# A change to a kernel

A Trainium2 kernel in raw Bass. Each change is traced through the code before it is run; then its result is given, and at the end why.

## The inputs

From the reference program:

~~~python
D_MODEL = 1024
BATCH = 1
SEQ = 512
DEPTH = 1
SB_HEADS = 8
SB_HEAD_DIM = 64
SB_WIDTH = SB_HEADS * SB_HEAD_DIM
SB_BLOCK = 128
GLA_HEADS = 4
GLA_DK = 64
GLA_DV = 128
GLA_KW = GLA_HEADS * GLA_DK
GLA_VW = GLA_HEADS * GLA_DV
GLA_RANK = 16
GLA_TAU = 16.0
GLA_CHUNK = 64
D_FF = 2816
CONV_WIDTH = 3
EPS = 1e-6
IN_SIZES = (SB_WIDTH, SB_WIDTH, SB_WIDTH,
            GLA_KW, GLA_KW, GLA_VW, GLA_VW,
            GLA_RANK,
            D_MODEL, D_MODEL)
IN_TOTAL = sum(IN_SIZES)
DEPTH_2 = 2
N_MIXERS = 2
N_A_LAYERS = (DEPTH_2 + 1) // 2
N_B_LAYERS = DEPTH_2 // 2
CHUNK = 128
GATE_WIDTH = D_MODEL
GATE_GROUPS = 8
GATE_GROUP_DIM = GATE_WIDTH // GATE_GROUPS
WINDOW_DILATIONS = ((128, 1), (512, 4), (2048, 16))
N_DIL_GROUPS = len(WINDOW_DILATIONS)
ATT_HEADS = 8
HEAD_DIM = 64
ATT_WIDTH = ATT_HEADS * HEAD_DIM
N_BUCKETS = 32
MAX_EXACT = N_BUCKETS // 2
REL_MAX_DISTANCE = max(w for w, _ in WINDOW_DILATIONS)
D_FF_2 = 4 * D_MODEL
NEG_INF = -1e30
def setup_inputs(seed=0):
    out = dict(first_inputs(seed))
    for name, value in second_inputs(seed + 1).items():
        if name != "x":
            out[name + "_2"] = value
    return out
def setup_inputs(seed=0):
    import zlib
    import numpy as np
    out = dict(_drawn_inputs(seed))
    spreads = {}
    factors = {'b_gate': 8.0,
     'b_alpha': 2.968,
     'gla_norm_g': 6.777,
     'norm_ffn_g': 3.176,
     'conv_b': 8.0,
     'a_ln_g_2': 2.889,
     'a_ln_b_2': 7.053}
    for name, (base, spread) in spreads.items():
        noise = np.random.default_rng([zlib.crc32(name.encode()), seed]).standard_normal(out[name].shape)
        drawn = base * np.exp(spread * noise) if base else spread * noise
        out[name] = __import__('jax').numpy.asarray(drawn.astype(out[name].dtype))
    for name, factor in factors.items():
        out[name] = (out[name] * factor).astype(out[name].dtype)
    return out
~~~

## The kernel

This version passes the check below. Parts that the changes do not touch are left out, as marked.

~~~python
import math
from contextlib import ExitStack
import numpy as np
import concourse.bass as bass
from concourse import mybir
F32 = mybir.dt.float32
F32R = mybir.dt.float32r
ALU = mybir.AluOpType
ACT = mybir.ActivationFunctionType
AX = mybir.AxisListType.X
P = 128
T = 512
D = 1024
KD = D // P
# ... lines 15 to 147 left out
        self.eng, self.sem, self.n, self.i, self.step = eng, sem, 0, None, 0
# ... lines 149 to 159 left out
def build(nc, wst, gaw, xT, prm, cst, wup, wsT, bs, rb, onehot, fdram, out):
    es = ExitStack()
    with es:
        def sb(name, shape, dt=F32, st=es):
            return st.enter_context(nc.sbuf_tensor(name, shape, dt))
        def sem(name):
            return es.enter_context(nc.semaphore(name))
# ... lines 167 to 174 left out
        ident, ones = con[:, 0, :], con[:, 1, :]
        onesr = sb("onesr", [P, P], F32R)
# ... lines 177 to 179 left out
        with ExitStack() as m1:
            ssr = sb("ssr", [P, 2, T], F32R, m1)
        sq = sb("sq", [P, 2, T])
        rtmp = sb("rtmp", [P, T])
        ssum = sb("ssum", [P, T])
# ... lines 185 to 187 left out
        def bank(b, n=1):
            return PS[:, b * T:(b + n) * T]
# ... lines 190 to 278 left out
                return sqk[:, 2 * k, :], sqk[:, 2 * k + 1, :]
            return osr[:, 2 * (k - 2), :], osr[:, 2 * (k - 2) + 1, :]
        def stick(x):
            return stk[:, x, :]
        def keep(x):
            return stk[:, 3 + x, :]
        def stick_and_keep(x, c):
            return stk[:, x:x + 4:3, c]
        def weights_pair(x):
            return (sw[:, 2, :], sw[:, 5, :]) if x == 0 else (sw[:, 3, :], sw[:, 4, :])
        def turned_bank(p, x):
            return bank(5, 3) if x and p < 3 else bank(2, 3)
        def products_bank(p, x):
            return bank((2, 3)[x] if p < 3 else (7, 2)[x])
        def bias_of(p):
            return (bias_a if p < 2 else bias_b)[:, 2 * (p % 2):2 * (p % 2) + 2, :]
        def part_bank(m):
            return bank(PART_BANKS.get(m, (A0["dilout"] + m) % 2))
        def up_bank(m):
            return bank(UP_BANKS.get(m, (A0["up10"] + m) % 2))
        def half_cols(half):
            return slice(half * T // 2, (half + 1) * T // 2)
        def half_bank(half):
            return bank((A0["down11"] + KD - 1 + half) % 2)[:, 0:T // 2]
        def half_tiles(half):
            return range(half * NT // 2, (half + 1) * NT // 2)
        def mixed_halves(g):
            return bank(2 + 2 * (g % 2), 2).rearrange("p (t h c) -> p t h c", h=2, c=P)
        def out_pair(j):
            return orr[j][:, 0, :], orr[j][:, 1, :]
        def step_bank(n):
            return bank(4 + n % 2).rearrange("p (x c) -> p x c", x=2)
        def logit_half(n):
            return bank(2, 2).rearrange("p (x h c) -> p x h c", x=2, h=2)[:, :, n % 2, :]
        def bank_logits_done(n):
            return n + 1 if n >= PAIRED else n - n % 2 + 2
        def sum_halves():
            both = bank(6)[:, 0:2 * P].rearrange("p (x h d) -> p x h d", x=2, h=2)
            return both[:, :, 0, :], both[:, :, 1, :]
        def step_out(n):
            p, part, t = step_of(n)
            o = oA[:, t, p, 0:DEN] if part else oB[:, 3 - t, p, 0:DEN]
            return o.rearrange("p (x d) -> p x d", x=2)
        def first_col(n):
            return P if step_of(n)[1:] == (1, 0) else 0
        def weigh(eng, p, parts):
            return [eng.tensor_tensor(o, o, cAB[:, k, :, p, :].unsqueeze(3).to_broadcast([P, NT, 2, DH]), ALU.mult)
                    for k, o in ((k, tile[:, :, p, 0:DEN].rearrange("p t (x d) -> p t x d", d=DH)) for k, tile in parts)]
        def hl(tile, k):
            return tile[:, 0, k, :], tile[:, 1, k, :]
        s_raw = [sem("raw0_loaded"), sem("raw1_loaded")]
        s_hi = sem("unit_hi_done")
        s_split = sem("unit_split_done")
        s_unit = sem("unit_multiplied")
        s_par = sem("params_loaded")
        s_h0 = [sem(f"h{m}_loaded") for m in range(KD)]
        s_gld = sem("decay_weights_loaded")
        s_gaz = sem("decay_weights_zeroed")
        s_gah = sem("decay_weights_hi_done")
        s_gas = sem("decay_weights_split")
        s_gam = sem("decay_rows_multiplied")
        s_fld = [sem("unit0_first_half_loaded"), sem("unit1_first_half_loaded")]
        s_fhi = sem("first_half_hi_done")
        s_fsp = sem("first_half_split")
        s_pin = sem("decay_inputs_loaded")
        s_con = sem("constants_made")
        s_wz = sem("warm_up_zeroed")
        s_cst = sem("constants_loaded")
        s_free = sem("acc_bank_free")
        s_xhi = sem("x_hi_done")
        s_x = sem("x_split_done")
        s_sqd = sem("square_done")
        s_ss = sem("square_summed")
        s_ssp = sem("square_sums_split")
        s_nmm = sem("mean_square_multiplied")
        s_nsq = sem("rms_done")
        s_rb = sem("inverse_rms_done")
        s_rbb = sem("inverse_rms_spread")
        s_r = sem("operand_split_done")
        s_dch = sem("vector_chain")
# ... lines 359 to 364 stand in the diff
        s_goc = sem("gla_outputs_half_copied")
        s_gdn = sem("gla_outputs_normed")
        s_yad = sem("branches_added")
        s_lnd = sem("v_normalized")
        s_srs = sem("sb_restarts_made")
        s_gpe = sem("gla_multiplied")
        s_gdv = sem("gla_vector_done")
        s_gac = sem("gla_scalar_done")
        s_gpo = sem("gla_masked")
        s_sqk = sem("sb_qk_split")
        s_spe = sem("sb_multiplied")
        s_svs = sem("sb_values_split")
        s_sbk = sem("sb_stick_and_keep_done")
        s_sgs = sem("sb_gate_sigmoid_done")
        s_spo = sem("sb_masked")
        s_swt = sem("sb_weights_done")
        s_swh = sem("sb_weights_hi_done")
        s_swl = sem("sb_weights_split")
        s_swp = sem("sb_output_halves_swapped")
        s_sob = sem("sb_output_copied")
        s_sig = sem("gate_sigmoid_done")
        s_cv = sem("conv_done")
        s_ge = sem("gelu_done")
        s_gns = sem("gain_products_done")
        s_gnc = sem("gain_roots_done")
        s_cts = sem("token_sums_multiplied")
        s_ctr = sem("token_rms_done")
        s_ctk = sem("token_inverse_rms_done")
        s_csp = sem("token_inverse_rms_spread")
        s_h2 = sem("first_block_normed")
        s_cac = sem("v_gelu_done")
        s_agg = sem("v_statistics_done")
        s_lns = sem("v_deviation_done")
        s_vhi = sem("v_hi_done")
        s_wsm = sem("position_sums_multiplied")
        s_bs2 = sem("position_bias_done")
        s_wsr = sem("position_weights_split")
        s_grw = sem("spatial_gate_rows_done")
        s_uhi = sem("gated_hi_done")
        s_spa = sem("positions_mixed")
        s_sgv = sem("positions_evicted")
        s_gu = sem("u_gelu_done")
        s_cpo = sem("position_weights_masked")
        s_cld = sem("position_inputs_loaded")
        s_ms = sem("relu_squared")
        s_dld = sem("bias_inputs_loaded")
        s_fst = sem("bias_rows_stored")
        s_bld = sem("bias_loaded")
        s_bhi = sem("bias_weights_split")
        s_boh = sem("bias_one_hot_rounded")
        s_bmm = sem("bias_rows_multiplied")
        s_bdv = sem("bias_rows_copied")
        s_dqk = sem("dilated_qk_split")
        s_dtv = sem("dilated_v_transposed")
        s_dvs = sem("dilated_v_split")
        s_dlo = sem("dilated_logits_multiplied")
        s_dof = sem("dilated_outputs_copied")
        s_min = sem("dilated_maxima_compared")
        s_mex = sem("merge_factors_done")
        s_fac = sem("first_merge_factors_ready")
        s_pmr = sem("first_pairs_merged")
        s_mrg = sem("dilated_merged")
        s_dop = sem("dilated_projection_part")
        s_otr = sem("dilated_outputs_transposed")
        s_dtr = sem("dilated_transposed")
        s_dpv = sem("dilated_values_multiplied")
        s_dad = sem("dilated_bias_added")
        s_dlg = sem("dilated_logits_done")
        s_dco = sem("dilated_outputs_half_copied")
        s_dac = sem("dilated_exp_done")
        s_dhi = sem("dilated_probs_hi_done")
        s_dsp = sem("dilated_probs_split")
        s_perm = sem("dilated_rows_permuted")
        s_out = sem("out_stored")
        s_fin = sem("out_ready")
        s_half = sem("last_half_multiplied")
        block = es.enter_context(nc.Block())
        def gla_out(x):
            return bank((5, 2)[x], 2).rearrange("p (t h c) -> p t h c", h=2, c=P)
        def sbank(x, n):
# ... lines 445 to 456 left out
        def _(sp):
# ... lines 458 to 467 left out
            sp.dma_start(con[:, :, :], cst[:, 0:2 * P].rearrange("p (a b) -> p a b", a=2)).then_inc(s_cst, 16)
# ... lines 469 to 484 left out
        def _(pe):
# ... lines 486 to 492 left out
            def x_tile(k):
                return xhi[:, k, :], xlo[:, k, :]
            def dense(u, a, groups, xs, i=None, us=0, as_=0, tick=None, banks=(0, 1), free=False):
                flat = [(g, t) for g, ts in enumerate(groups) for t in ts]
                for n, (g, (j, t, k)) in enumerate(flat):
                    if n == 0 or flat[n - 1][1][0] != j:
                        unit_ready(u + j, i, us)
                    first = n == 0 or flat[n - 1][0] != g
                    end = n + 1 == len(flat) or flat[n + 1][0] != g
                    if first and not free:
                        acc_wait(a + g - (len(banks) - 2), i, as_)
                    ins = mm3(pe, bank(banks[(a + g) % len(banks)]), w_tile((u + j) % SLOTS, t), xs(k), first, end)
                    if n + 1 == len(flat) or flat[n + 1][1][0] != j:
                        ins.then_inc(s_unit, 1)
                    if tick and n % 2:
                        tick(n // 2)
            def full(n_units):
                return [[(j, k, k) for k in range(UT)] for j in range(n_units)]
            def fresh(xs, made, count):
                def tile(k):
                    pe.wait_ge(made, count + k + 1)
                    return xs(k)
                return tile
            def two_units(u, a, xs, early, own=None):
                for ks in (range(early), range(early, UT)):
                    for j in range(2):
                        if ks[0] == 0:
                            unit_ready(u + j)
                            if own is None:
                                acc_wait(a + j)
                        for k in ks:
                            ins = mm3(pe, bank(own[j] if own else (a + j) % 2), w_tile((u + j) % SLOTS, k), xs(k), k == 0, k == UT - 1)
                        if ks[-1] == UT - 1:
                            ins.then_inc(s_unit, 1)
            def loop(name, turns, nu, groups, xs, made, count, before=None, done=0, early=0, own=None):
                u, a, g = U0[name], A0[name], len(groups)
                assert nu % SLOTS == 0 and g % 2 == 0 and done % g == 0
                if done:
                    pass
                elif early:
                    two_units(u, a, fresh(xs, made, count), early, own)
                    if own:
                        pe.wait_ge(s_free, a)
                    dense(u, a + 2, groups[2:], xs, free=own is not None)
                else:
                    dense(u, a, groups[:1], fresh(xs, made, count))
                    if before:
                        norm(before)
                        dense(u, a + 1, groups[1:2], xs)
                        dense(u, a + 2, groups[2:3], xs, banks=(THIRD_BANK,) * 2, free=True)
                        dense(u, a + 3, groups[3:], xs)
                    else:
                        dense(u, a + 1, groups[1:], xs)
                with pe.Fori(max(1, done // g), turns, 1) as i:
                    dense(u, a, groups, xs, i, nu, g)
            def over_partitions(o, hi_, lo_):
                pe.matmul(o, onesr[:, :], hi_, start=True, stop=False)
                return pe.matmul(o, onesr[:, :], lo_, start=False, stop=True)
            def norm(name):
                pe.wait_ge(s_ssp, N0[name])
                over_partitions(bank(7), ssr[:, 0, :], ssr[:, 1, :]).then_inc(s_nmm, 1)
            pe.wait_ge(s_wz, 1)
            for _ in range(WARM):
                pe.matmul(bank(7), sq[:, 0, 0:P], sq[:, 0, :], start=True, stop=True)
            for j, k in START_PRODUCTS:
                if j == "ga":
                    if k == 0:
                        pe.wait_ge(s_gas, 1)
                    pe.wait_ge(s_xhi, k + 1)
                    pe.matmul(bank(GA_BANK), ga_weights(k), xhi[:, k, :], start=k == 0, stop=False)
                    pe.wait_ge(s_x, k + 1)
                    ins = pe.matmul(bank(GA_BANK), ga_weights(k), xlo[:, k, :], start=False, stop=k == KD - 1)
                    if k == KD - 1:
                        ins.then_inc(s_gam, 1)
                else:
                    if k == 0:
                        pe.wait_ge(s_fsp, j + 1)
                    if k == KD // 2:
                        unit_ready(j)
                    ins = mm3(pe, bank(START_BANKS.get(j, A0["gla"])), w_tile(j, k), x_tile(k), k == 0, k == KD - 1)
# ... lines 573 to 581 stand in the diff
                if p:
                    pe.wait_ge(s_gdv, 4)
                else:
                    pe.wait_ge(s_free, A0["ga"] + 1)
                pe.matmul(bank(7), wu[:, p * P:(p + 1) * P], ga[:, :], start=True, stop=True).then_inc(s_gdm, 1)
            def turn(p):
                pe.wait_ge(s_free, A0["gla"] + GLA_UNITS.index(("vb", p)) + 1)
                pe.wait_ge(s_gdc, 3 * p + 3)
                if p:
                    pe.wait_ge(s_gdv, 8)
                    pe.wait_ge(s_gac, 2)
                for n, src in enumerate((gt[:, 7, :], gf[:, 2, :], gf[:, 3, :])):
                    for t in range(NT):
                        ins = pe.transpose(bank(2 + n)[:, t * P:(t + 1) * P], src[:, t * P:(t + 1) * P], ident)
                    ins.then_inc(s_gpe, 1)
                for t in range(NT):
                    c = slice(t * P, (t + 1) * P)
                    mm3_heads(pe, [(bank(5 + x)[:, c], (gqk[r, 2, c], gqk[r, 3, c]), (gqk[r, 0, c], gqk[r, 1, c]))
                                   for x, r in enumerate(HEAD_ROWS)], t == 0, (s_gpe,) if t == NT - 1 else ())
            def states(p):
                pe.wait_ge(s_gdv, 8 * p + 3)
                for x in range(2):
                    for n in range(7):
                        r = slice(64 * (n % 2), 64 * (n % 2) + 64)
                        c = slice((n // 2) * P, (n // 2 + 1) * P)
                        ins = mm3(pe, sbank(x, n),
                                  (gtok[r, 0, c], gtok[r, 1, c]), (gtok[r, 2 + 2 * x, c], gtok[r, 3 + 2 * x, c]),
                                  n < 2, True, skip_group_check=True)
                    ins.then_inc(s_gpe, 1)
            def outputs(p, q):
                if q < 2:
                    pe.wait_ge(s_gdv, 8 * p + 5 + q)
                    for t in range(NT):
                        c = slice(t * P, (t + 1) * P)
                        both = gla_out(q)[:, t, :, :]
                        pe.matmul(both, gtok[:, 2 + 2 * q, c], gatr[:, 2 * q:2 * q + 2, c], start=t % 2 == 0, stop=False,
                                  skip_group_check=True)
                        pe.matmul(both[:, 0, :], gtok[:, 3 + 2 * q, c], gatr[:, 2 * q, c], start=False, stop=True, skip_group_check=True)
                for n in range(1, 8) if q == 3 else ():
                    c = slice(n * GCH, (n + 1) * GCH)
                    half = slice((n % 2) * GCH, (n % 2 + 1) * GCH)
                    for x, r in enumerate(HEAD_ROWS):
                        pe.matmul(gla_out(x)[:, n // 2, :, half], gstr[r, 0, n, :], gqk[r, 0:2, c], start=False, stop=False,
                                  skip_group_check=True)
                    for x, r in enumerate(HEAD_ROWS):
                        ins = pe.matmul(gla_out(x)[:, n // 2, 0, half], gstr[r, 1, n, :], gqk[r, 0, c], start=False, stop=True,
                                        skip_group_check=True)
                        if n == 7:
                            ins.then_inc(s_gpe, 1)
            def norms(p):
                for x in range(2):
                    pe.wait_ge(s_gdv, 8 * p + 7 + x)
                    over_partitions(bank(5 + x), gatr[:, 2 * x, :], gatr[:, 2 * x + 1, :]).then_inc(s_gpe, 1)
            before = None
            for what, p in GLA_PLAN:
                if (what, p) in GLA_UNITS:
                    n = GLA_UNITS.index((what, p))
                    tick = None
                    if before == "outputs":
                        tick = lambda q: outputs(p_before, q)
                    if n in START_BANKS and n > 1:
                        dense(U0["gla"] + n, A0["gla"] + n, full(1), x_tile, banks=(START_BANKS[n],) * 2, free=True,
                              tick=lambda q: start_norm() if q == 0 else None)
                    elif n in BEHIND_START:
                        if BEHIND_START[n]:
                            pe.wait_ge(s_free, BEHIND_START[n])
                        dense(U0["gla"] + n, A0["gla"] + n, full(1), x_tile, free=True,
                              tick=lambda q: decay(0) if n == 3 and q == 0 else None)
                    elif n > 1:
                        dense(U0["gla"] + n, A0["gla"] + n, full(1), x_tile, tick=tick)
                elif what == "decay":
                    if p:
                        decay(p)
                elif what == "turn":
                    turn(p)
                elif what == "states":
                    states(p)
                elif what == "norms":
                    norms(p)
                before, p_before = what, p
# ... lines 662 to 743 left out
            def token_sums():
                pe.wait_ge(s_ss, S0["ffout"] + 2 * KD)
                for n, src in enumerate((ssum2, ssum)):
                    for t in range(NT):
                        ins = pe.matmul(bank(7)[:, NT * n + t:NT * n + t + 1], src[:, t * P:(t + 1) * P], ones[:, 0:1],
# ... lines 749 to 794 left out
            for n in range(2):
                ins = over_partitions(bank(4 + n), wsr[:, 0, 4 * n:4 * n + 4, :], wsr[:, 1, 4 * n:4 * n + 4, :])
# ... lines 797 to 821 left out
            def last_sums(half):
                tiles = half_tiles(half)
                for part, (made, count, src) in enumerate(((s_ss, S0["down11"] + KD - 1, ssum),
                                                           (s_sqd, S0["down11"] + KD + half, sq[:, (KD - 1) % 2, :]))):
                    pe.wait_ge(made, count)
                    for t in tiles:
                        ins = pe.matmul(bank(7)[:, t:t + 1], src[:, t * P:(t + 1) * P], ones[:, 0:1], start=part == 0 and t == tiles[0],
                                        stop=part == 1, skip_group_check=True)
                ins.then_inc(s_nmm, 1)
# ... lines 831 to 1002 left out
        def _(act):
# ... lines 1004 to 1012 left out
            def x_hi(m, xn, g, sn, i=None, s=0, mi=None):
                hm = h[:, m, :]
                if sn >= 2:
                    act.wait_ge(s_ss, at(sn - 1, i, s))
# ... lines 1017 to 1022 left out
            def rms(name):
                act.wait_ge(s_nmm, N0[name] + 1)
# ... lines 1025 to 1059 left out
            act.wait_ge(s_gam, 1)
# ... lines 1061 to 1150 left out
            with act.Fori(0, 2, 1) as i:
                for m in range(4):
# ... lines 1153 to 1156 left out
                    act.wait_ge(s_ss, at(sn, i, 8))
# ... lines 1158 to 1209 left out
            def mlp(layer, g):
                for half in range(2):
# ... lines 1212 to 1236 left out
                    else:
# ... lines 1238 to 1246 left out
                        def last_rms(half):
                            t = half_tiles(half)
                            act.wait_ge(s_nmm, N0["down11"] + 1 + half)
                            act.activation(rtok[:, t[0]:t[-1] + 1], bank(7)[:, t[0]:t[-1] + 1], ACT.Sqrt, bias=eps[:, 0:1],
                                           scale=1.0 / D).then_inc(s_nsq, 1)
                        act.wait_ge(s_ss, S0[dn] + KD - 2)
# ... lines 1253 to 1297 left out
                attend(tick)
            for m in range(KD):
                if m == 1:
                    hi(U0["dilout"] + 3)
                act.wait_ge(s_free, A0["dilout"] + 4 + m + 1)
                x_hi(m, None, G_MLP2 + 1, S0["dilout"] + m)
            hi(U0["up10"])
            hi(U0["up10"] + 1)
            rms("dilout")
            mlp(1, None)
        @block.vector
        def _(dve):
            chain = Chain(dve, s_dch)
            def lo(u, i=None, s=0):
                n = u + LOOK
                if n >= NU:
                    return
                dve.wait_ge(s_hi, at(n + 1, i, s))
                dve.tensor_tensor(wlo[:, n % SLOTS, :], raw[:, n % 2, :], whi[:, n % SLOTS, :].bitcast(F32),
                                  ALU.subtract).then_inc(s_split, 1)
            def x_lo(m, xn, g, i=None, s=0, mi=None):
                dve.wait_ge(s_xhi, at(xn + 1, i, s))
                gain = par[:, 8 * g + m:8 * g + m + 1] if mi is None else par[:, bass.ds(mi + 8 * g, 1)]
                dve.scalar_tensor_tensor(xlo[:, m, :], h[:, m, :], gain, xhi[:, m, :].bitcast(F32), ALU.mult,
                                         ALU.subtract).then_inc(s_x, 1)
            def sums_split(name):
                dve.wait_ge(s_ss, S0[name] + KD)
                split(ssr[:, 0, :], ssr[:, 1, :], ssum[:, :], s_ssp)
            def inverse_rms(name):
                dve.wait_ge(s_nsq, N0[name] + 1)
                dve.reciprocal(rbc[:, :], rtmp[:, :]).then_inc(s_rb, 1)
                dve.wait_ge(s_rb, N0[name] + 1)
            def split(hi_, lo_, src, sem_=None):
                chain(dve.tensor_copy(hi_, src))
                ins = dve.tensor_tensor(lo_, src, hi_.bitcast(F32), ALU.subtract)
                if sem_ is None:
                    chain(ins)
                else:
                    ins.then_inc(sem_, 1)
            def residual(name, turns, nu, ng, g, own=None):
                u, a = U0[name], A0[name]
                step = nu // ng
                def group(m, b, i=None):
                    for j in range(m * step, (m + 1) * step):
                        lo(u + j, i, nu)
                    dve.wait_ge(s_unit, at(u + (m + 1) * step, i, nu))
                    hm = h[:, at(m, i, ng), :]
                    dve.tensor_tensor(hm, hm, bank(b), ALU.add).then_inc(s_free, 1)
                    if g is not None:
                        x_lo(m if i is None else i * ng + m, X0[name] + m, g, i, ng, None if i is None else i * ng + m)
                if own:
                    for m in range(ng):
                        group(m, own[m] if m < len(own) else (a + m) % 2)
                with dve.Fori(1 if own else 0, turns, 1) as i:
                    for m in range(ng):
                        group(m, (a + m) % 2, i)
            def rows(u, a, dst, i=None, us=0, b=None):
                dve.wait_ge(s_unit, at(u + 1, i, us))
                dve.tensor_tensor(dst, bank(a % 2 if b is None else b), rbc[:, :], ALU.mult).then_inc(s_free, 1)
            dve.memset(sq[:, :, :], 0.0).then_inc(s_wz, 1)
            dve.wait_ge(s_par, 16)
            def first_sum(m):
                dve.wait_ge(s_sqd, m + 1)
                if m == 1:
                    dve.tensor_tensor(ssum[:, :], sq8[:, 0, :], sq8[:, 1, :], ALU.add).then_inc(s_ss, 2)
                else:
                    dve.wait_ge(s_ss, m)
                    dve.tensor_tensor(ssum[:, :], ssum[:, :], sq8[:, m, :], ALU.add).then_inc(s_ss, 1)
            for what, m in START_ORDER:
                if what == "ga":
                    dve.wait_ge(s_gah, 1)
                    dve.tensor_tensor(ga_weights()[:, :, GA:2 * GA], gaf[:, :, :], ga_weights()[:, :, 0:GA].bitcast(F32),
                                      ALU.subtract).then_inc(s_gas, 1)
                elif what == "x":
                    x_lo(m, m, G_MIX)
                else:
                    c = START_HALVES[what == "second"]
                    dve.wait_ge(s_hi if what == "second" else s_fhi, m + 1)
                    dve.tensor_tensor(wlo[:, m, c], raw[:, m, c], whi[:, m, c].bitcast(F32),
                                      ALU.subtract).then_inc(s_split if what == "second" else s_fsp, 1)
# ... lines 1378 to 1388 stand in the diff
            def normed(f):
                dve.wait_ge(s_gac, f + 1)
                o = o_gla[:, f, :]
                chain(dve.reciprocal(grm[:, f, :], grm[:, f, :]))
                dve.scalar_tensor_tensor(o, o, par[:, C_GG + f:C_GG + f + 1], grm[:, f, :], ALU.mult, ALU.mult).then_inc(s_gdn, 1)
            def outputs(p):
                for x in range(2):
                    dve.wait_ge(s_goc, 2 * p + x + 1)
                    o = o_gla[:, 2 * p + x, :]
                    o4 = o.rearrange("p (t c) -> p t c", c=P)
                    chain(dve.tensor_tensor(o4, gla_out(x)[:, :, 1, :], o4, ALU.add))
                    chain(dve.tensor_tensor(gatt[:, x, :], o, o, ALU.mult))
                    split(gatr[:, 2 * x, :], gatr[:, 2 * x + 1, :], gatt[:, x, :], s_gdv)
            before = None
            for what, p in DVE_GLA_PLAN:
                E = 11 * p
                if (what, p) in GLA_UNITS:
                    n = GLA_UNITS.index((what, p))
                    if n:
                        lo(U0["gla"] + n)
                    dst = gate(p) if what == "gate" else gf[:, ("q", "k", "va", "vb").index(what), :]
                    rows(U0["gla"] + n, A0["gla"] + n, dst, b=START_BANKS.get(n))
                elif what == "cumulate":
                    if p == 0:
                        dve.wait_ge(s_pin, 32)
                    ba = par[:, C_BA + p:C_BA + p + 1]
                    dve.wait_ge(s_gad, 2 * p + 1)
                    chain(dve.tensor_scalar(gt[:, 0, :], bank(7), ba, 0.0, ALU.add, ALU.min))
                    chain(dve.tensor_tensor(gt[:, 0, :], gt[:, 0, :], gt[:, 1, :], ALU.subtract))
                    cum = gt[:, 2, :]
                    dve.tensor_tensor_scan(cum, smask[:, :], gt[:, 0, :], 0.0, ALU.mult, ALU.add).then_inc(s_gdc, 1)
                    dve.wait_ge(s_gdc, 3 * p + 1)
                    c3 = cum.rearrange("p (n c) -> p n c", c=GCH)
                    lastc = c3[:, :, GCH - 1:GCH].to_broadcast([P, 8, GCH])
                    dve.tensor_tensor(gt[:, 3, :].rearrange("p (n c) -> p n c", c=GCH), lastc, c3, ALU.subtract).then_inc(s_gdc, 1)
                elif what == "scale":
                    dve.wait_ge(s_gad, 2 * p + 2)
                    dve.wait_ge(s_free, A0["gla"] + GLA_UNITS.index(("k", p)) + 1)
                    chain(dve.scalar_tensor_tensor(gt[:, 0, :], gf[:, 0, :], DH ** -0.5, gt[:, 4, :], ALU.mult, ALU.mult))
                    split(gqk[:, 0, :], gqk[:, 1, :], gt[:, 0, :])
                    chain(dve.tensor_tensor(gt[:, 1, :], gf[:, 1, :], gt[:, 5, :], ALU.mult))
                    split(gqk[:, 2, :], gqk[:, 3, :], gt[:, 1, :])
                    dve.tensor_tensor(gt[:, 7, :], gf[:, 1, :], gt[:, 6, :], ALU.mult).then_inc(s_gdc, 1)
                elif what == "turn":
                    for n in range(3):
                        dve.wait_ge(s_gpe, E + 1 + n)
                        split(gtok[:, 2 * n, :], gtok[:, 2 * n + 1, :], bank(2 + n), s_gdv)
                    for x in range(2):
                        dve.wait_ge(s_gpe, E + 4 + x)
                        dve.tensor_copy(gatt[:, x, :], bank(5 + x)).then_inc(s_gat, 1)
                elif what == "states":
                    for x in range(2):
                        r = slice(64 * x, 64 * x + 64)
                        dve.wait_ge(s_gpe, E + 6 + x)
                        for n in range(1, 8):
                            ds = sbank(x, n - 1)[r, :]
                            if n == 1:
                                chain(dve.tensor_copy(gst[r, 1, :], ds))
                            else:
                                chain(dve.scalar_tensor_tensor(gst[r, n, :], gst[r, n - 1, :], gt[r, 4, n * GCH - 1:n * GCH], ds,
                                                               ALU.mult, ALU.add))
                    split(gstr[:, 0, 1:8, :], gstr[:, 1, 1:8, :], gst[:, 1:8, :], s_gdv)
                    for x in range(2):
                        dve.wait_ge(s_gpo, 2 * p + x + 1)
                        split(gatr[:, 2 * x, :], gatr[:, 2 * x + 1, :], gatt[:, x, :], s_gdv)
                elif what == "normed":
                    normed(p)
                if before == "outputs":
                    outputs(p_before)
                before, p_before = what, p
            def qk(u, a, p, which=(0, 1), ahead=True):
                for j in which:
                    if ahead:
                        lo(u + j)
                    dve.wait_ge(s_unit, u + j + 1)
                    if p:
                        dve.wait_ge(s_spe, 6 * p - 3)
                    dst = sq[:, j, :]
                    dve.scalar_tensor_tensor(dst, bank((a + j) % 2), DH ** -0.5 if j == 0 else 1.0, rbc[:, :], ALU.mult,
                                             ALU.mult).then_inc(s_free, 1)
                    dve.wait_ge(s_free, a + j + 1)
                    split(sqk[:, 2 * j, :], sqk[:, 2 * j + 1, :], dst, s_sqk)
# ... lines 1471 to 1486 left out
            for p in range(4):
# ... lines 1488 to 1519 left out
                if p == 3:
                    split(*ogla_pair(2), o_gla[:, 2, :], s_r)
                    dve.wait_ge(s_spe, E + 3)
                    for k in range(2):
                        split(*ogla_pair(k), o_gla[:, k, :], s_r)
                lo(u + SB_G)
                if p == 3:
                    gate_rows()
                    split(*ogla_pair(3), o_gla[:, 3, :], s_r)
# ... lines 1529 to 1546 left out
            for j in range(KD):
# ... lines 1548 to 1552 left out
                if j == 2:
                    dve.wait_ge(s_sob, 3)
                    for k in range(3):
                        split(xhi[:, k, :], xlo[:, k, :], o_sb[:, k, :], s_r)
# ... lines 1557 to 1562 left out
                if j >= 4:
                    lo(u)
                    for m in range(2):
                        f = 2 * j + m - KD
                        dve.wait_ge(s_yad, f + 1)
                        split(yr[:, 0, f, :], yr[:, 1, f, :], yf[:, m, :], s_r)
                if j == 2:
                    output(3)
                    split(xhi[:, 3, :], xlo[:, 3, :], swapped[:, :], s_r)
# ... lines 1572 to 1578 left out
            def hidden_tile(m, i=None):
# ... lines 1580 to 1596 left out
                split(hid[:, 0, k, :], hid[:, 1, k, :], gl[:, m, :], s_r)
# ... lines 1598 to 1613 left out
            split(wsr[:, 0, :, :], wsr[:, 1, :, :], wsf[:, :, :], s_wsr)
# ... lines 1615 to 1690 left out
            def mlp(layer, g):
                for half in range(2):
# ... lines 1693 to 1697 left out
                    def up_split(m, i=None):
                        dve.wait_ge(s_ms, at(k0 + m + 1, i, 4))
                        k = m if i is None else i * 4 + m
                        split(mh[:, 0, k, :], mh[:, 1, k, :], ms[:, m % 2, :], s_r)
# ... lines 1702 to 1706 left out
                    if layer == 0:
                        for m in range(first):
                            up_unit(m, bank(THIRD_BANK if m == 2 else (A0[up] + m) % 2))
                            if m == 5 and half == 0:
# ... lines 1711 to 1715 left out
                                split(b_hi, b_lo, groups, s_bhi)
# ... lines 1717 to 1756 left out
            def out_of_bank(k):
# ... lines 1758 to 1774 left out
                split(dqk[:, o, 2 * j, :], dqk[:, o, 2 * j + 1, :], dst, s_dqk)
# ... lines 1776 to 1808 left out
            def outputs_split(j, b):
# ... lines 1810 to 1812 left out
                split(o_hi, o_lo, b3, s_r)
# ... lines 1814 to 1832 left out
            def attend(tick):
# ... lines 1834 to 1845 left out
                if tick in V_SPLIT_AT:
# ... lines 1847 to 1850 left out
                    split(dvt[:, v % 3, 0, :], dvt[:, v % 3, 1, :], bank(7), s_dvs)
# ... lines 1852 to 1905 left out
        def _(pool):
            chain = Chain(pool, s_pch)
            def sum_squares(name, tiles=KD):
                for m in range(tiles):
                    n = S0[name] + m
                    pool.wait_ge(s_sqd, n + 1)
                    if m == 0:
                        ins = pool.tensor_copy(ssum[:, :], sq[:, 0, :])
                    else:
                        pool.wait_ge(s_ss, n)
                        ins = pool.tensor_tensor(ssum[:, :], ssum[:, :], sq[:, n % 2, :], ALU.add)
                    ins.then_inc(s_ss, 1)
# ... lines 1918 to 1948 left out
            for m in range(KD):
                for n, dst in ((2 * m, ssum), (2 * m + 1, ssum2)):
# ... lines 1951 to 1953 left out
                    else:
                        pool.wait_ge(s_ss, S0["ffout"] + n - 1)
                        ins = pool.tensor_tensor(dst[:, :], dst[:, :], sq[:, n % 2, :], ALU.add)
                    ins.then_inc(s_ss, 1)
# ... lines 1958 to 1992 left out
def constants():
    keep = np.tile((np.arange(T) % GCH != 0).astype(np.float32), (P, 1))
    one = np.ones((P, P), np.float32)
# ... lines 1996 to 2067 left out
~~~

## The check

Each version is built for the chip and then run in the instruction-level simulator with its race detector on. The run must end, and the outputs must be finite and agree with the reference within bounds. A version can fail by a data race, a semaphore race, a deadlock, NaN or inf, wrong values, a read of memory that it has not written, or a refusal by the build. The simulator fills memory that was never written with NaN and refuses most reads of bytes that still belong to an earlier tile.

## Change 1, to the kernel above

~~~diff
--- before.py
+++ after.py
@@ -359,6 +359,7 @@
         s_ach = sem("scalar_chain")
         s_pch = sem("pool_chain")
         s_gat = sem("gla_scores_copied")
+        s_fss = sem("first_square_sums_split")
         s_gdm = sem("decay_multiplied")
         s_gdc = sem("decay_vector_done")
         s_gad = sem("decay_scalar_done")
@@ -573,9 +574,8 @@
                     if k == KD - 1:
                         ins.then_inc(s_unit, 1)
             def start_norm():
-                pe.wait_ge(s_cst, 16)
-                pe.wait_ge(s_ss, KD)
-                pe.matmul(bank(7), ones, ssum[:, :], start=True, stop=True).then_inc(s_nmm, 1)
+                pe.wait_ge(s_fss, 1)
+                over_partitions(bank(7), ssr[:, 0, :], ssr[:, 1, :]).then_inc(s_nmm, 1)
             def decay(p):
                 if p == 0:
                     pe.wait_ge(s_pin, 32)
@@ -1378,11 +1378,13 @@
                 for n in SUMS_BEHIND.get((what, m), ()):
                     first_sum(n)
             lo(2 - LOOK)
+            dve.wait_ge(s_cst, 16)
+            chain(dve.tensor_copy(onesr[:, :], ones))
             for n in range(5, KD):
                 first_sum(n)
+            dve.wait_ge(s_ss, KD)
+            split(ssr[:, 0, :], ssr[:, 1, :], ssum[:, :], s_fss)
             lo(0)
-            dve.wait_ge(s_cst, 16)
-            chain(dve.tensor_copy(onesr[:, :], ones))
             inverse_rms("start")
             dve.wait_ge(s_gam, 1)
             dve.tensor_tensor(ga[:, :], bank(GA_BANK)[0:2 * GA, :], rbc[0:2 * GA, :], ALU.mult).then_inc(s_free, 1)
~~~

### Trace

1. The diff, hunk by hunk.
 - Hunk 1 adds the semaphore `s_fss`.
 - Hunk 2 changes `start_norm` on PE. The waits on `s_cst` and `s_ss` go, as does the fp32 product of `ones` and `ssum`. In their place come a wait on `s_fss` >= 1 and two fp32r products, `onesr` by `ssr[:, 0, :]` and by `ssr[:, 1, :]`, into bank 7, incrementing `s_nmm`.
 - Hunk 3, on DVE, moves the `s_cst` wait and the `onesr` copy ahead of sums 5 to 7. It then adds a wait on `s_ss` >= 8 and a split of `ssum` into `ssr`, before `lo(0)`.

2. Hunk 1: does the name or the count matter? `s_fss` gets one increment, from the last instruction of `split(..., s_fss)`, and one PE wait for 1. No loop repeats it. About a hundred names are listed against the 256 hardware semaphores on the core, of which some are reserved. Closed.

3. Sum count: `first_sum(1)` adds 2 to `s_ss`, and m = 2 to 7 add 1 each. Before m = 2 the wait is 2; before m = 7 it is 7; at the end the count is 8 = KD. `dve.wait_ge(s_ss, KD)` is met by DVE's own last sum, so the split reads a finished `ssum`.

4. `split`: `chain(dve.tensor_copy(hi_, src))` writes `ssr[:, 0, :]`. The subtract then reads it back and writes `ssr[:, 1, :]`. `chain` supplies a wait between the two; its body is left out, but `s_dch` is its semaphore and other splits use it in this form. The Trainium skill's VectorE page says that same-engine read-after-write needs such a wait. PE starts after the subtract, so both halves are written. Closed.

5. `onesr`: the copy follows `s_cst` >= 16 and is chained, then DVE goes on to `s_fss`. PE's wait on `s_fss` therefore covers both `onesr` and, through DVE, the constants that later transposes read as `ident`. The removed `s_cst` and `s_ss` waits are replaced transitively. Operands are fp32r on both sides, [128,128] by [128,512], with output 512 fp32 = 2048 bytes, one bank. Closed.

6. Deadlock? DVE now needs the constants' DMA before sums 5 to 7, and PE needs DVE's split. The split needs no result of `start_norm`; `inverse_rms("start")` still stands after it. No printed cycle.

7. Where does `ssr` live? It is entered on `m1`: `with ExitStack() as m1: ssr = sb("ssr", [P, 2, T], F32R, m1)`. The block closes at once, which frees the space. The next allocation is `sq = sb("sq", [P, 2, T])`. Both take 2*512*4 = 4096 bytes per partition, so `sq` takes the bytes just freed: `ssr[:, 0, :]` and `sq[:, 0, :]` are the same 2048 bytes.

8. Who uses `sq` at the start? DVE does `dve.memset(sq[:, :, :], 0.0).then_inc(s_wz, 1)`. PE waits for that, then runs `WARM` times `pe.matmul(bank(7), sq[:, 0, 0:P], sq[:, 0, :], ...)`. Each reads the 2048 bytes that the new split overwrites. The start's squares are in `sq8`, so they do not stand in between.

9. Does anything order the last warm-up read before the DVE copy to `ssr[:, 0, :]`? The warm-up products carry no `then_inc`. DVE's waits up to the split are `s_par`, `s_gah`, `s_xhi`, `s_hi`, `s_fhi`, `s_sqd`, `s_ss`, `s_cst` and the chain: DMA, rounding and squaring, or DVE itself. The DVE waits `s_nsq` (in `inverse_rms`) and `s_gam`, which descend from PE, are both after the split.

10. Could ACT carry a PE edge? `lo(2 - LOOK)` waits for `s_hi` >= 3. `lo(u)` stages unit u + LOOK before the wait for unit u, so SLOTS exceeds LOOK, and `lo(0)` stands apart from `lo(2 - LOOK)` as the later unit; unit 2 should not need a freed slot. ACT's `act.wait_ge(s_gam, 1)` is printed, but its place relative to the third rounding is not, because lines 1025 to 1059 are left out. No printed edge covers the warm-up.

11. The old version wrote `ssr` only in later norms, long after DVE had waited on PE. After the new read, the next users of `sq` stand behind `s_nmm`, `s_nsq` and the DVE wait, so that side closes.

12. Weighing: arithmetic, counts and operands close. The early write to `ssr` over the warm-up's `sq` has no printed ordering with PE's reads, and a race detector meets it before any value matters. The remaining doubt is an unseen ACT edge. Forecast: a data race between the DVE copy and PE's warm-up reads.

Verdict before the run: it fails with a data race (chance of passing: 24 in 100).

### Result

The version failed with a data race.

~~~text
RaceCondition: Single-core race (core 0)
WRITE(ssr) without proper synchronization with prior op READ(sq) which is PE instruction #2, but this WRITE is only synchronized with PE instructions through #0.
Prior Instruction I-120 :  PE Matmult out=[dt.float32@ps_set+3584:[[4096, 128], [1, 512]]] in=[dt.float32@sq_set:[[1024, 128], [1, 512]], dt.float32@sq_set:[[1024, 128], [1, 128]]] start_tensor_calc=True stop_tensor_calc=True tile_size=(128, 128) tile_position=(0, 0) 
Current Instruction I-10708 : DVE TensorCopy wait:S[square_summed]>=8 out=[dt.float32r@ssr_set:[[1024, 128], [1, 512]]] in=[dt.float32@ssum_set:[[512, 128], [1, 512]]]  update:S[vector_chain]++1
~~~

## Trying a fix

Steps 7 to 9 found it: the `TensorCopy` I-10708 writes `ssr` over the `sq` bytes that warm-up product I-120, PE #2, reads, while DVE is synchronized only through PE #0. The last warm-up product must signal DVE; separate space for `ssr` would rest on an unseen total.

~~~diff
--- before.py
+++ after.py
@@ -361,4 +361,5 @@
         s_gat = sem("gla_scores_copied")
         s_fss = sem("first_square_sums_split")
+        s_wmd = sem("warm_up_multiplied")
         s_gdm = sem("decay_multiplied")
         s_gdc = sem("decay_vector_done")
@@ -555,5 +556,6 @@
             pe.wait_ge(s_wz, 1)
             for _ in range(WARM):
-                pe.matmul(bank(7), sq[:, 0, 0:P], sq[:, 0, :], start=True, stop=True)
+                ins = pe.matmul(bank(7), sq[:, 0, 0:P], sq[:, 0, :], start=True, stop=True)
+            ins.then_inc(s_wmd, 1)
             for j, k in START_PRODUCTS:
                 if j == "ga":
@@ -1384,4 +1386,5 @@
                 first_sum(n)
             dve.wait_ge(s_ss, KD)
+            dve.wait_ge(s_wmd, 1)
             split(ssr[:, 0, :], ssr[:, 1, :], ssum[:, :], s_fss)
             lo(0)
~~~

Matmuls complete in program order, so one increment on the last warm-up product covers every read of `sq`. The products need only `s_wz`, which DVE raises earlier, so the wait closes no cycle. The count is one increment and one wait. The remaining risk is a later writer of `sq` in left-out lines that overtakes the new reads of `ssr`; the printed path through `s_nmm` and `s_nsq` makes that unlikely, so a pass is expected. Chance of passing: 88 in 100.

The patched version passed the check.

The run confirms that ordering the split behind the warm-up clears the race, though the patched version was not run on a chip. It cures the fault and keeps the whole change; it gives up the freedom of DVE to split during the warm-up. "The last warm-up product must signal DVE" is too strong: a signal on a later PE product that stands before `start_norm` would also cover those reads.

## Why change 1 failed

The rule that decides is the message's: a write needs a wait that covers another engine's earlier read of the same bytes. In the passing kernel the start norm read `ssum` directly and did not touch `ssr` there. On a chip (not run) the values would likely not suffer: the warm-up's bank 7 result is overwritten by `start_norm` with `start=True`, and no printed line reads it first.

The trace in hindsight. The forecast was right, and steps 7 to 9 decided it. Step 10 rested on left-out lines, lines 1025 to 1059, and reasoned loosely about `SLOTS` and `LOOK`; the message settles that doubt against an ACT edge. Step 4 took the body of `chain` on trust, and step 11 relied on calls that are left out. The patched version's pass bears out the arithmetic and deadlock checks of steps 2, 3, 5 and 6 in the simulator.

To carry over. When a change moves the first write of a scratch buffer earlier, find which other buffer shares its bytes after a closed allocation scope, and check that the writer has waited, directly or through another engine's waits, on the last access under the other name or on an instruction of that engine that is sure to complete after it.
